# A change to a kernel

A Trainium2 kernel in Tile for eight cores. Each change is traced through the code before it is run; then its result is given, and at the end why.

## The inputs

From the reference program:

~~~python
D_MODEL = 1024
BATCH = 1
SEQ = 256
DEPTH = 2
N_HEADS = 16
QK_NOPE_DIM = 64
QK_ROPE_DIM = 32
QK_DIM = QK_NOPE_DIM + QK_ROPE_DIM
V_HEAD_DIM = 64
Q_LORA_RANK = 384
KV_LORA_RANK = 256
ROPE_THETA = 10000.0
Q_BLOCK = 128
HYENA_WIDTH = 1024
HYENA_ORDER = 2
SHORT_CONV_WIDTH = 3
FILTER_EMB_DIM = 33
FILTER_HIDDEN = 64
DECAY_TARGET = 1e-2
FAST_DECAY_PCT = 0.3
SLOW_DECAY_PCT = 1.5
N_EXPERTS = 16
EC_CAPACITY_FACTOR = 2
EXPERT_FF = 1408
N_BRANCHES = 2
RMS_EPS = 1e-6
COL_Q = 0
COL_KV = COL_Q + Q_LORA_RANK
COL_KROPE = COL_KV + KV_LORA_RANK
COL_HYENA = COL_KROPE + QK_ROPE_DIM
COL_GATE = COL_HYENA + (HYENA_ORDER + 1) * HYENA_WIDTH
IN_COLS = COL_GATE + N_BRANCHES * D_MODEL
kernel_name = "hybrid_mla_hyena_ec_moe_encoder"
~~~

The reference program's inputs, by name, type and shape, before any split over the cores:

~~~text
x: bfloat16 [1, 256, 1024]
norm1_w: bfloat16 [2, 1024]
w_in: bfloat16 [2, 1024, 5792]
q_a_norm_w: bfloat16 [2, 384]
w_q_b: bfloat16 [2, 384, 1536]
kv_a_norm_w: bfloat16 [2, 256]
w_kv_b: bfloat16 [2, 256, 2048]
q_norm_w: bfloat16 [2, 96]
k_norm_w: bfloat16 [2, 96]
short_conv_w: bfloat16 [2, 3, 3072]
short_conv_b: bfloat16 [2, 3072]
filt_w1: bfloat16 [2, 33, 64]
filt_b1: bfloat16 [2, 64]
filt_freq1: bfloat16 [2, 64]
filt_w2: bfloat16 [2, 64, 64]
filt_b2: bfloat16 [2, 64]
filt_freq2: bfloat16 [2, 64]
filt_w3: bfloat16 [2, 64, 2048]
filt_skip: bfloat16 [2, 2, 1024]
w_attn_branch: bfloat16 [2, 1024, 1024]
w_hyena_branch: bfloat16 [2, 1024, 1024]
w_out: bfloat16 [2, 1024, 1024]
norm2_w: bfloat16 [2, 1024]
router_w: bfloat16 [2, 1024, 16]
expert_w_gate: bfloat16 [2, 16, 1024, 1408]
expert_w_up: bfloat16 [2, 16, 1024, 1408]
expert_w_down: bfloat16 [2, 16, 1408, 1024]
~~~

## The kernel

This version passes the check below. Parts that the changes do not touch are left out, as marked.

~~~python
import math
from contextlib import ExitStack
import ml_dtypes
import numpy as np
import concourse.bass as bass
from concourse import mybir
BF = mybir.dt.bfloat16
F32 = mybir.dt.float32
F16 = mybir.dt.float16
ACT = mybir.ActivationFunctionType
ALU = mybir.AluOpType
AX = mybir.AxisListType
NCORE = 8
ALLC = ("core_a", "core_b", "hbm")
S, D, L = 256, 1024, 2
NLAT = 672
COL_HY, COL_GATE = 672, 3744
FF = 1408
NF = 384
EPS = 1e-6
NR = 8
UNIT = 11264
XS = 1.0 / 16.0
# ... lines 24 to 51 left out
    to = t + S // 2
# ... lines 53 to 71 left out
    tt = pos / S
# ... lines 73 to 80 left out
def kernel(tc, ins, outs):
    nc = tc.nc
    V, A, G, T, SY = nc.vector, nc.scalar, nc.gpsimd, nc.tensor, nc.sync
# ... lines 84 to 95 left out
    with ExitStack() as es:
        cst = es.enter_context(tc.sbuf_pool(name="cst", bufs=1))
        tiny = es.enter_context(tc.sbuf_pool(name="tiny", bufs=1))
        mp = es.enter_context(tc.sbuf_pool(name="mp", bufs=1))
        pools = {k: es.enter_context(tc.psum_pool(name=k, bufs=n)) for k, n in (("ps", 4), ("ph", 3), ("pf", 1))}
        def pst(shape, dt=F32, name="pst", pool="ps"):
            return pools[pool].tile(shape, dt, name=name, tag=pool)
        def at_(off, shape, dt, name):
            return mp.tile(shape, dt, name=name, tag=name, offset=off)
        O_XT, O_B1, O_B3, O_B4, O_B5, O_T = 0, 4096, 8192, 12288, 16384, 20480
        O_HS1, O_TB = 52256, 56352
        O_RING = O_TB + UNIT
        O_AW = O_RING + NR * UNIT
        O_F = O_RING + (NR - 1) * UNIT
        NOSYNC = mybir.DependencyInfo(mybir.DependencyClass.NoSync, mybir.DependencyReason.DATA)
        SYNC = mybir.DependencyInfo(mybir.DependencyClass.Sync, mybir.DependencyReason.DATA)
        feats = cst.tile([33, 256], F32, name="feats")
        G.dma_start(out=feats[:], in_=feats_d[:, :])
        fw1 = cst.tile([33, L, 64], BF, name="fw1")
        G.dma_start(out=fw1[:], in_=ins["filt_w1"].rearrange("l k n -> k l n"))
# ... lines 116 to 126 stand in the diff
        A.dma_start(out=ch[:, 0:144], in_=ch_d[:, 0:144])
        for i, nm in enumerate(("filt_b1", "filt_freq1", "filt_b2", "filt_freq2")):
            A.dma_start(out=fvb[:, i : i + 1], in_=ins[nm].rearrange("l (p u) -> (l p) u", u=1))
        identb = cb[:, 0:128]
        ident = ch[:, 0:128]
        ones = ch[:, 128:144]
        Fz16 = ch[:, 144:912].rearrange("p (n f) -> p n f", n=2)
        Gi16 = ch[:, 912:1936].rearrange("p (k t) -> p k t", k=4)
        cf = cst.tile([128, cf_np.shape[1]], F32, name="cf")
# ... lines 136 to 140 left out
        AWL = (
# ... lines 142 to 145 left out
            ("wgt", [128, 8, 2, 128]),
            ("wab", [128, 8, 128]),
            ("whb", [128, 8, 128]),
            ("wo", [128, 8, 128]),
        )
        aw = [{}, {}]
        def load(after, **kw):
            i = SY.dma_start(**kw)
# ... lines 154 to 160 stand in the diff
                    off = O_AW + 2 * UNIT
                if nm in names:
                    t = at_(off, shape, BF, f"{nm}_{l}")
                    aw[l][nm] = t
                    if nm == "wlat":
                        for h in range(2):
                            load(after, out=t[:, 4 * h : 4 * h + 4], in_=wi[:, 4 * h : 4 * h + 4, 0:NLAT])
                    elif nm in ("why", "wgt"):
                        c0 = COL_HY if nm == "why" else COL_GATE
                        for q in range(shape[2]):
                            load(after, out=t[:, :, q, :], in_=wi[:, :, bass.ds(pid * 128 + (c0 + q * 1024), 128)])
                    elif nm in ("wqb", "wkvb"):
# ... lines 173 to 179 stand in the diff
        slots = [ring + [O_TB] + AW2 + [O_B3], ring[3:8] + [O_TB] + AW2 + ring[0:3] + [O_B3]]
        mw = [[{}, {}], [{}, {}]]
        halved = {}
        def moe_load(l, us, after=None, halves=(0, 1)):
            for u in us:
                e, k = divmod(u, 6)
                off = slots[l][u]
                d = mw[l][e]
                nm = f"mw{l}_{u}"
                if k < 4:
# ... lines 190 to 196 stand in the diff
                        h = 2 * halves[0]
                        load(after, out=t[:, h : h + 2], in_=wv[:, h : h + 2])
                        halved[nm] = t
                    for i in range(4):
                        d[kn, c0 + i] = t[:, i]
                else:
                    h = k - 4
                    t = at_(off, [128, 11, 512], BF, nm)
                    load(after, out=t[:], in_=ins["expert_w_down"][l, e].rearrange("(p c) n -> p c n", c=11)[:, :, h * 512 : h * 512 + 512])
                    d["wd", h] = t
        attn_load(0, [nm for nm, _ in AWL[:5]])
        SY.dma_start(out=cf[:], in_=cf_d[:, :])
        qkn = cst.tile([128, 2, L * 96], BF, name="qkn")
        SY.dma_start(out=qkn[:, 0], in_=ins["q_norm_w"].rearrange("l d -> (l d)").partition_broadcast(128))
        SY.dma_start(out=qkn[:, 1], in_=ins["k_norm_w"].rearrange("l d -> (l d)").partition_broadcast(128))
        scw = cst.tile([128, L * 4, 3], BF, name="scw")
        SY.dma_start(out=scw[:, 0:6], in_=ins["short_conv_w"].rearrange("l j (q c) -> c (l j) q", q=3)[bass.ds(pid * 128, 128)])
# ... lines 214 to 222 stand in the diff
        cl = at_(O_TB, [128, cl_np.shape[1]], F32, "cl")
        Fz32 = cl[:, 0:768].rearrange("p (n f) -> p n f", n=2)
        Gi32 = cl[:, 768:1792].rearrange("p (k t) -> p k t", k=4)
        SY.dma_start(out=cl[:], in_=cl_d[:, :])
        SY.dma_start(out=ch[:, 144:], in_=ch_d[:, 144:])
        attn_load(0, [nm for nm, _ in AWL[5:]])
        fw2 = cst.tile([128, 64], BF, name="fw2")
        G.dma_start(out=fw2[:], in_=ins["filt_w2"].rearrange("l k n -> (l k) n"))
        fw3 = cst.tile([128, 2, 128], BF, name="fw3")
        G.dma_start(out=fw3[:], in_=ins["filt_w3"].rearrange("l k (o c) -> (l k) o c", o=2)[:, :, bass.ds(pid * 128, 128)])
        dec = cst.tile([128, 2, 128], F32, name="dec")
        G.dma_start(out=dec[:], in_=dec_d[bass.ds(pid, 1)].rearrange("o p n c -> (o p) n c"))
        skip = cst.tile([1, L, 2, 128], BF, name="skip")
        G.dma_start(out=skip[:], in_=ins["filt_skip"].rearrange("(u l) o c -> u l o c", u=1))
        FS = at_(O_F, [128, 5632], F16, "FS")
        def fs_(o, shape, dt=F32):
            n = int(np.prod(shape[1:])) * (2 if dt == F32 else 1)
            v = FS[0 : shape[0], o // 2 : o // 2 + n]
            if dt == F32:
                v = v.bitcast(F32)
            if len(shape) == 3:
                v = v.rearrange("p (a b) -> p a b", a=shape[1])
# ... lines 245 to 258 stand in the diff
            for _ in range(n):
# ... lines 260 to 280 stand in the diff
        def rstd_of(parts, o):
            rs_n[0] += 1
            k = o.shape[1]
            v, hv, y = (tn([128, 8], nm)[:, 0:k] for nm in ("rsv", "rsh", "rsy"))
            ti = tn([128, 8], "rsi", I32)[:, 0:k]
            for sl, ssq_ap, n, eps in parts:
                V.tensor_scalar(out=v[:, sl], in0=ssq_ap, scalar1=1.0 / n, scalar2=eps, op0=ALU.mult, op1=ALU.add)
            V.tensor_scalar(out=ti, in0=v.bitcast(I32), scalar1=1, scalar2=None, op0=ALU.logical_shift_right)
            V.tensor_scalar(out=y.bitcast(I32), in0=ti, scalar1=-1.0, scalar2=float(0x5F375A86), op0=ALU.mult, op1=ALU.add)
# ... lines 290 to 295 left out
        def mlp(order):
            w1f, w2f, w3f = fs_(3072, [33, 128]), fs_(3584, [128, 128]), fs_(4096, [128, 256])
            v, kq, h1, h2 = (fs_(5120 + 1024 * i, [128, 256]) for i in range(4))
# ... lines 299 to 305 left out
            V.tensor_copy(out=w3f, in_=fw3[:].rearrange("p o c -> p (o c)"))
            hin, wm, kk = feats[:], w1f, 33
            for i in range(2):
                p = pst([128, 256], name=f"mlp{i}", pool="pf")
                mi = T.matmul(p[:], lhsT=wm[:kk, :], rhs=hin[:kk, :], start=True, stop=True)
                tc.add_manual_dep(mi.ins, order.ins.name, NOSYNC)
                V.tensor_scalar(out=v, in0=p[:], scalar1=fv[:, 2 * i : 2 * i + 1], scalar2=fv[:, 2 * i + 1 : 2 * i + 2], op0=ALU.add, op1=ALU.mult)
                V.tensor_scalar(out=kq, in0=v, scalar1=12582912.0, scalar2=-12582912.0, op0=ALU.add, op1=ALU.add)
                V.tensor_tensor(out=v, in0=v, in1=kq, op=ALU.subtract)
                h = (h1, h2)[i]
# ... lines 316 to 322 stand in the diff
            for n in range(2):
# ... lines 324 to 330 stand in the diff
                op=ALU.mult,
            )
            A.activation(out=ha, in_=hd, func=ACT.Abs)
            pn = pst([128, 512], name=f"hn{l}", pool="pf")
            for n in range(2):
                T.matmul(pn[0:1, 256:512], lhsT=ones[:, 0:1], rhs=ha[:, n], start=(n == 0), stop=(n == 1))
            for o in range(2):
                for n in range(2):
                    T.matmul(pn[:, o : o + 1], lhsT=ha[:, n, o * 128 : o * 128 + 128], rhs=ones[:, 0:1], start=(n == 0), stop=(n == 1))
            rnT = tiny.tile([128, 2], F32, name=f"rnT{l}")
            V.reciprocal(out=rnT[:], in_=pn[:, 0:2])
            V.tensor_tensor(out=rn[0:1], in0=pn[0:1, 256:512], in1=skip[:, l].rearrange("u o c -> u (o c)"), op=ALU.mult)
# ... lines 343 to 355 stand in the diff
        for _ in range(14):
            T.matmul(w0[:], lhsT=zt[:, 0:128], rhs=zt[:], start=True, stop=True)
        xT = at_(O_XT, [128, 8, 256], BF, "xT_in")
        for h in range(2):
# ... lines 360 to 372 stand in the diff
            V.tensor_tensor(out=sq[:, 3:8], in0=xT[:, 3:8], in1=xT[:, 3:8], op=ALU.mult)
            p = pst([128, 2], name=f"ssq{nm}")
            for tt in range(2):
                for c in range(8):
                    T.matmul(p[:, tt : tt + 1], lhsT=sq[:, c, tt * 128 : tt * 128 + 128], rhs=ones[:, 0:1], start=(c == 0), stop=(c == 7))
            s = tiny.tile([128, 2], F32, name=f"s{nm}")
# ... lines 379 to 385 stand in the diff
            hp = l == 0
            DT = F32 if hp else F16
            idt = identf if hp else ident
            xw = at_(O_B1, [128, 8, 256], F16, f"xw{l}")
            for c in range(8):
                if hp or c % 3 == 2:
                    xi = A.activation(out=xw[:, c], in_=xT[:, c], func=ACT.Copy, scale=n1f[:, l, c : c + 1])
                else:
                    xi = V.tensor_scalar(out=xw[:, c], in0=xT[:, c], scalar1=n1f[:, l, c : c + 1], scalar2=None, op0=ALU.mult)
# ... lines 395 to 400 left out
            np_ = len(xws)
            s1 = norm_stats(xT, f"a{l}", EPS if hp else EPS * XS * XS, O_B3)
            if l == 0:
                mlp_out = mlp(xt_i)
            lsl = [pst([128, 256], name=f"lat{l}{m}", pool=("ps", "ph")[m // 3])[:] for m in range(5)]
            lat_is = []
# ... lines 407 to 443 left out
            q_ps = pst([128, 2, 192], name=f"q{l}")
            for tt in range(2):
                for m in range(3):
                    for i, ll in enumerate(lats):
                        T.matmul(q_ps[:, tt], lhsT=ll[:, m, tt * 128 : tt * 128 + 128], rhs=a["wqb"][:, m], start=(m == 0 and i == 0), stop=(m == 2 and i == np_ - 1))
            kv_ps = pst([128, 2, 2, 128], name=f"kv{l}")
            for tt in range(2):
                for m in range(2):
# ... lines 452 to 458 stand in the diff
            sp = pst([128, 256], name=f"s1b{l}", pool="ph")
            for tt in range(2):
                T.transpose(sp[:, tt * 128 : tt * 128 + 128], s1x[:, tt], identf)
            S1B = at_(O_H + 6176, [128, 256], F32, f"S1B{l}")
            A.copy(out=S1B[:], in_=sp[:])
            uP = at_(O_H, [128, 3, 258], DT, f"uP{l}")
            V.tensor_scalar(out=uP[:, :, 0::257], in0=S1B[:, 0:6].rearrange("p (q e) -> p q e", q=3), scalar1=0.0, scalar2=None, op0=ALU.mult)
            uc = at_(O_H + 3104, [128, 3, 256], DT, f"uc{l}")
            scwf = tiny.tile([128, 4, 3], F32, name=f"scwf{l}")
            for ci in (
                V.tensor_copy(out=scwf[:, 0:3], in_=scw[:, 3 * l : 3 * l + 3]),
                V.tensor_copy(out=scwf[:, 3], in_=scw[:, 6 + l]),
# ... lines 471 to 477 stand in the diff
                    for i, xx in enumerate(xws):
                        ui = T.matmul(p[:], lhsT=a["why"][:, c, q], rhs=xx[:, c], start=(c == 0 and i == 0), stop=(c == 7 and i == np_ - 1))
                ut_i = V.tensor_tensor(out=uP[:, q, 1:257], in0=p[:], in1=S1B[:], op=ALU.mult)
                A.activation(out=uc[:, q], in_=uP[:, q, 1:257], func=ACT.Identity, scale=scwf[:, 1, q : q + 1], bias=scwf[:, 3, q : q + 1])
# ... lines 482 to 488 stand in the diff
                    A.copy(out=ucT[:, :, q], in_=utq[:])
                Fz, Gi = (Fz32, Gi32) if hp else (Fz16, Gi16)
                z = ucT[:, :, 0]
                for n in range(2):
                    zp = pst([96, 4, 128], name=f"zf{l}{n}", pool="ph")
                    for m in range(4):
                        for tt in range(2):
                            T.matmul(zp[:, m], lhsT=Fz[:, tt, m * 96 : m * 96 + 96], rhs=z[:, tt], start=(tt == 0), stop=(tt == 1))
                    H = flt[l][0][:, :, n * 128 : n * 128 + 128]
                    m1 = at_(O_H + 3104, [96, 4, 128], DT, f"m1{l}{n}")
                    m2 = at_(O_H + 7200, [96, 4, 128], DT, f"m2{l}{n}")
                    V.tensor_tensor(out=m1[:], in0=zp[:], in1=H[:, 0:4], op=ALU.mult)
                    V.tensor_tensor(out=m2[:, 0:2], in0=zp[:, 2:4], in1=H[:, 4:6], op=ALU.mult)
                    V.tensor_tensor(out=m2[:, 2:4], in0=zp[:, 0:2], in1=H[:, 6:8], op=ALU.mult)
                    ys = [m1, m2]
                    if hp:
# ... lines 505 to 510 stand in the diff
                        yq = pst([128, 2, 128], name=f"yj{l}{n}", pool="ph")
                        yps[1] = yq[:, 1]
                    for k, yy in enumerate(ys):
# ... lines 514 to 527 stand in the diff
                vv = at_(O_T + 15872, [128, 2, 2, 64], F16, f"vv{l}")
                qkf = qk[:].rearrange("p n h c -> p (n h) c")
                r8 = tiny.tile([128, 8], F32, name=f"r8{l}")
                for tt in range(2):
                    A.activation(out=qk[:, tt, 0:2].rearrange("p h c -> p (h c)"), in_=q_ps[:, tt], func=ACT.Copy, scale=sA[:, 0, tt : tt + 1])
                    V.tensor_scalar(out=qk[:, tt, 2:4, 0:64], in0=kv_ps[:, tt, :, 0:64], scalar1=sA[:, 1, tt : tt + 1], scalar2=None, op0=ALU.mult)
                    V.tensor_scalar(out=qk[:, tt, 2:4, 64:96], in0=kr_ps[:, tt].unsqueeze(1).broadcast_to([128, 2, 32]), scalar1=s1[:, tt : tt + 1], scalar2=None, op0=ALU.mult)
                for tt in range(2):
                    A.activation(out=qks[:, 4 * tt : 4 * tt + 4], in_=qkf[:, 4 * tt : 4 * tt + 4], func=ACT.Square)
                    V.tensor_reduce(out=r8[:, 4 * tt : 4 * tt + 4], in_=qks[:, 4 * tt : 4 * tt + 4], axis=AX.X, op=ALU.add)
# ... lines 538 to 540 left out
                scale = 96 ** -0.5
                for j in range(2):
                    sl = qk[:, :, 2 * j : 2 * j + 2]
                    wv = qkn[:, j, l * 96 : l * 96 + 96].unsqueeze(1).unsqueeze(1).broadcast_to([128, 2, 2, 96])
# ... lines 545 to 573 left out
                for i, qsrc in enumerate(qkbs):
                    qkT = at_((O_T + 5120, O_T + 10752)[i], [96, 4, 256], F16, f"qkTs{l}{i}")
                    for jj in range(2):
                        qkT_ps = pst([96, 2, 256], F16, name=f"qkT{l}{i}{jj}")
                        for j in range(2):
                            for tt in range(2):
                                ti = T.transpose(qkT_ps[:, j, tt * 128 : tt * 128 + 128], qsrc[:, tt, 2 * jj + j], ident)
                                if i == 0 and jj == 0 and j == 0 and tt == 0:
                                    tc.add_manual_dep(ti.ins, ui.ins.name, NOSYNC)
# ... lines 583 to 588 left out
                atn = at_(O_T + 15360, [128, 2, 128], F16, f"at{l}")
# ... lines 590 to 608 left out
                for h in range(2):
                    pT_ps = pst([128, 2, 256], F16, name=f"pT{l}{h}")
                    for kt in range(2):
                        for tt in range(2):
                            T.transpose(pT_ps[:, kt, tt * 128 : tt * 128 + 128], pes[h][:, tt, kt * 128 : kt * 128 + 128], ident)
                    pT = at_(O_T + 2560 + 1024 * h, [128, 2, 256], F16, f"pTs{l}{h}")
                    V.tensor_copy(out=pT[:], in_=pT_ps[:])
                    o_ps = pst([128, 2, 64], name=f"o{l}{h}")
                    for tt in range(2):
# ... lines 618 to 690 stand in the diff
            for tt in range(2):
                for c in range(8):
                    li = T.matmul(lg_ps[:, tt], lhsT=xT[:, c, tt * 128 : tt * 128 + 128], rhs=rwn[:, l, c], start=(c == 0), stop=(c == 7))
            s2 = norm_stats(xT, f"m{l}", EPS * XS * XS, O_B1)
            lg = tiny.tile([128, 2, 18], F32, name=f"lgs{l}")
            V.tensor_tensor(out=lg[:], in0=lg_ps[:], in1=s2[:].unsqueeze(2).broadcast_to([128, 2, 18]), op=ALU.mult)
            nm = tiny.tile([128, 2], F32, name=f"nm{l}")
            V.tensor_reduce(out=nm[:], in_=lg[:, :, 2:18], axis=AX.X, op=ALU.max, negate=True)
            for tt in range(2):
                ex = A.activation(out=lg[:, tt], in_=lg[:, tt], func=ACT.Exp, bias=nm[:, tt : tt + 1])
# ... lines 701 to 710 left out
            for tt in range(2):
# ... lines 712 to 715 left out
                tc.add_manual_dep(xe.ins, ex.ins.name, NOSYNC)
            wl = warm(14, xi_, "ph")
            ars = [pst([128, 2, 256], name=f"ar{l}{k}", pool=("ps", "pf")[k]) for k in range(2)]
            for e in range(2):
                for ar in ars:
                    for tt in range(2):
                        ai = T.transpose(ar[:, e, tt * 128 : tt * 128 + 128], afb[:, tt * 2 + e], identf)
                        tc.add_manual_dep(ai.ins, wl.ins.name, NOSYNC)
# ... lines 724 to 729 left out
            for e in range(2):
# ... lines 731 to 734 left out
                for tt in range(2):
                    i = e * 2 + tt
                    V.tensor_scalar(out=P4[:, tt, 32 * e : 32 * e + 32], in0=io32[:, 0:32], scalar1=rk[:, 0, i : i + 1], scalar2=rk[:, 1, i : i + 1], op0=ALU.add, op1=ALU.is_equal)
            for e in range(2):
                V.tensor_copy(out=PG[:, :, e].rearrange("p t (q s) -> p t q s", q=4), in_=P4[:, :, 32 * e : 32 * e + 32].unsqueeze(2).broadcast_to([128, 2, 4, 32]))
            xss = []
            for e in range(2):
                xs_ps = pst([128, 8, 32], name=f"xs{l}{e}")
                for c in range(8):
# ... lines 744 to 750 stand in the diff
                for tt in range(2):
                    T.matmul(gt_ps[:, e : e + 1], lhsT=PG[:, tt, e], rhs=afh[:, tt, e : e + 1], start=(tt == 0), stop=(tt == 1))
            gt = tiny.tile([128, 2], F32, name=f"gts{l}")
            V.tensor_scalar(out=gt[:], in0=gt_ps[:], scalar1=0.5 * XS, scalar2=None, op0=ALU.mult)
            pt_ps = pst([64, 256], F16, name=f"pt{l}")
            for tt in range(2):
                T.transpose(pt_ps[:, tt * 128 : tt * 128 + 128], P4[:, tt], ident)
            pt = at_(O_M + 25600, [64, 256], F16, f"pts{l}")
            A.copy(out=pt[:], in_=pt_ps[:])
            PT = at_(O_M + 4096, [64, 8, 256], F16, f"PT{l}")
            with tc.collective(replica_groups=groups, shared_outs=[PT[:]], sems=1) as cc:
                (recv,) = cc.sems
                cc.remote_dma_broadcast_einops(PT[:], pt[:], remote_sem=recv, repeat="R p t -> S p R t")
                cc.wait_inc(recv, 16, acquire=[PT[:]])
            osb = at_(O_M + 12288, [64, 8, 128], F16, f"osb{l}")
            hts = []
            for e in range(2):
                m = mw[l][e]
                pl = ("ph", "ps")[e]
# ... lines 770 to 786 left out
            for e in range(2):
# ... lines 788 to 792 left out
                for q in range(4):
                    src = ops[q // 2][32 * q : 32 * q + 32, :].rearrange("p (s c) -> p s c", s=2)
                    sc_ap = gt[32 * q : 32 * q + 32, e : e + 1]
                    if q < 2:
                        ov = V.tensor_scalar(out=osb[32 * e : 32 * e + 32, 2 * q : 2 * q + 2, :], in0=src, scalar1=sc_ap, scalar2=None, op0=ALU.mult)
                    else:
                        A.activation(out=osb[32 * e : 32 * e + 32, 2 * q : 2 * q + 2, :], in_=src, func=ACT.Copy, scale=sc_ap)
            oR = at_(O_M + 16384, [64, 8, 128], F16, f"oR{l}")
            with tc.collective(replica_groups=groups, shared_outs=[oR[:]], sems=1) as cc:
                (recv,) = cc.sems
                cc.remote_dma_broadcast_einops(
                    oR[:], osb[:], remote_sem=recv, rearrange="R p S c -> S p R c"
                )
# ... lines 806 to 830 stand in the diff
                    A.mul(out=dst, in_=p[:], mul=1.0 / XS)
            (SY, A)[tt].dma_start(out=out[0, tt * 128 : tt * 128 + 128, :], in_=ob[:].rearrange("p q c -> p (q c)"))
~~~

## The check

Each version is built for the chip and then run in the instruction-level simulator with its race detector on. The run must end, and the outputs must be finite and agree with the reference within bounds. A version can fail by a data race, a semaphore race, a deadlock, NaN or inf, wrong values, a read of memory that it has not written, or a refusal by the build. The simulator fills memory that was never written with NaN and refuses most reads of bytes that still belong to an earlier tile. Tile gives a tile its slot at its first write; tiles of one tag take their slots in the order in which the code first writes them, while other ready work may be reordered; a deadlock over slots is found when the kernel is built. The race detector takes semaphore waits and drains, with what follows from them, as order. Queue order serves between TensorE's matmuls and transposes, except in the row-tile case below; on another engine it does not order a compute instruction's write after an earlier compute instruction's read, whatever the distance. It also counts as data races, when nothing orders them, two engines on one PSUM bank and 32-partition quadrant, reads included; two matmuls from different row tiles of one tiling mode into one bank and quadrant; and two Pool instructions in which different Q7 cores both read or both write the same 16 partitions, the cores being counted from each operand's start partition. A wait on an engine's compute instruction covers its earlier compute instructions. Most reads of SBUF or PSUM bytes last written under another tensor's name are refused, padding included.

## Change 1, to the kernel above

~~~diff
--- before.py
+++ after.py
@@ -116,11 +116,11 @@
         fvb = cst.tile([128, 4], BF, name="fvb")
         x_sb = at_(O_B5, [128, 2, 1024], BF, "x_sb")
         SY.dma_start(out=x_sb[:], in_=ins["x"][0].rearrange("(n p) d -> p n d", p=128))
-        n12 = cst.tile([128, 2, L, 8], BF, name="n12")
-        SY.dma_start(out=n12[:, 0], in_=ins["norm1_w"].rearrange("l (p c) -> p l c", c=8))
-        lan = cst.tile([128, 10], BF, name="lan")
-        SY.dma_start(out=lan[:, 0:6], in_=ins["q_a_norm_w"].rearrange("l (c p) -> p (l c)", p=128))
-        SY.dma_start(out=lan[:, 6:10], in_=ins["kv_a_norm_w"].rearrange("l (c p) -> p (l c)", p=128))
+        nl = cst.tile([42, 128], BF, name="nl")
+        r0 = 0
+        for nm, n in (("norm1_w", 16), ("norm2_w", 16), ("q_a_norm_w", 6), ("kv_a_norm_w", 4)):
+            SY.dma_start(out=nl[r0 : r0 + n], in_=ins[nm].rearrange("l (c p) -> (l c) p", p=128))
+            r0 += n
         cb = cst.tile([128, 128], BF, name="cb")
         A.dma_start(out=cb[:], in_=cb_d[:, :])
         ch = cst.tile([128, ch_np.shape[1]], F16, name="ch")
@@ -154,7 +154,7 @@
             if after is not None:
                 tc.add_manual_dep(i.ins, after.ins.name, SYNC)
         def attn_load(l, names, after=None):
-            wi = ins["w_in"][l].rearrange("(p c) n -> p c n", c=8)
+            wi = ins["w_in"][l].rearrange("(c p) n -> p c n", c=8)
             off = (O_AW, O_RING)[l]
             for nm, shape in AWL:
                 if l == 1 and nm == "wab":
@@ -173,7 +173,7 @@
                         load(after, out=t[:], in_=ins["w_q_b" if nm == "wqb" else "w_kv_b"][l].rearrange("(c p) n -> p c n", p=128))
                     else:
                         key = {"wab": "w_attn_branch", "whb": "w_hyena_branch", "wo": "w_out"}[nm]
-                        load(after, out=t[:], in_=ins[key][l].rearrange("(p c) n -> p c n", c=8))
+                        load(after, out=t[:], in_=ins[key][l].rearrange("(c p) n -> p c n", c=8))
                 off += 2 * int(np.prod(shape[1:]))
         ring = [O_RING + i * UNIT for i in range(NR)]
         AW2 = [O_AW, O_AW + UNIT]
@@ -190,7 +190,7 @@
                     key, kn = (("expert_w_gate", "wg"), ("expert_w_up", "wu"))[k // 2]
                     c0 = (k % 2) * 4
                     t = halved[nm] if nm in halved else at_(off, [128, 4, FF], BF, nm)
-                    wv = ins[key][l, e].rearrange("(p c) n -> p c n", c=8)[:, c0 : c0 + 4]
+                    wv = ins[key][l, e].rearrange("(c p) n -> p c n", c=8)[:, c0 : c0 + 4]
                     if len(halves) == 2:
                         load(after, out=t[:], in_=wv)
                     else:
@@ -214,9 +214,8 @@
         SY.dma_start(out=scw[:, 6:8], in_=ins["short_conv_b"].rearrange("l (q c) -> c l q", q=3)[bass.ds(pid * 128, 128)])
         x_own_b = cst.tile([128, 2, 128], BF, name="x_own_b")
         SY.dma_start(out=x_own_b[:], in_=ins["x"][0][:, bass.ds(pid * 128, 128)].rearrange("(n p) d -> p n d", p=128))
-        SY.dma_start(out=n12[:, 1], in_=ins["norm2_w"].rearrange("l (p c) -> p l c", c=8))
         rw = cst.tile([128, L, 8, 18], BF, name="rw")
-        rwv = ins["router_w"].rearrange("l (p c) e -> p l c e", c=8)
+        rwv = ins["router_w"].rearrange("l (c p) e -> p l c e", c=8)
         for l in range(L):
             SY.dma_start(out=rw[:, l, :, 2:18], in_=rwv[:, l])
             SY.dma_start(out=rw[:, l, :, 0:2], in_=rwv[:, l, :, bass.ds(pid * 2, 2)])
@@ -245,14 +244,15 @@
             return v
         Fh = fs_(0, [128, 2, 768], F16)
         G.dma_start(out=Fh.rearrange("p n f -> p (n f)"), in_=fh_d[:, :])
-        moe_load(0, range(NR - 2))
-        def gather16(src, dst):
+        moe_load(0, range(5))
+        moe_load(0, (6,), None, (0,))
+        def gather16(src, dst, pat="R p t -> S p R t"):
             with tc.collective(replica_groups=groups, shared_outs=[dst[:]], sems=1) as cc:
                 (recv,) = cc.sems
-                cc.remote_dma_broadcast_einops(dst[:], src[:], remote_sem=recv, repeat="R p c t -> S (R p) c t")
+                cc.remote_dma_broadcast_einops(dst[:], src[:], remote_sem=recv, repeat=pat)
                 cc.wait_inc(recv, 16, acquire=[dst[:]])
         wn_ = [0]
-        ev, lt = [None], [None]
+        ev = [None]
         def warm(n, after, pool="pf"):
             w = pst([128, 256], name=f"warm{wn_[0]}", pool=pool)
             wn_[0] += 1
@@ -260,21 +260,6 @@
                 i = T.matmul(w[:], lhsT=ident, rhs=Fz16[:, 0, 0:256], start=True, stop=True)
                 tc.add_manual_dep(i.ins, after.ins.name, NOSYNC)
             return i
-        def to16(src, name, off, pool="ps", fill=0):
-            r = at_(off, [16, 8, 256], F16, name) if isinstance(off, int) else off
-            for h in range(4):
-                p = pst([16, 2, 256], F16, name=f"{name}_p{h}", pool=pool)
-                for c2 in range(2):
-                    for tt in range(2):
-                        ti = T.transpose(p[:, c2, tt * 128 : tt * 128 + 128], src[:, tt, (h * 2 + c2) :: 8], ident)
-                if h % 2:
-                    ev[0] = V.tensor_copy(out=r[:, 2 * h : 2 * h + 2, :], in_=p[:])
-                else:
-                    A.copy(out=r[:, 2 * h : 2 * h + 2, :], in_=p[:])
-            lt[0] = ti
-            if fill:
-                warm(fill, ti)
-            return r
         rs_n = [0]
         def tn(shape, name, dt=F32, bufs=2):
             return tiny.tile(shape, dt, name=f"{name}_{rs_n[0]}", tag=name, bufs=bufs)
@@ -316,7 +301,7 @@
                 A.activation(out=h, in_=v, func=ACT.Sin, scale=6.283185)
                 hin, wm, kk = h, w2f, 128
             return h2, w3f
-        def filters(l, order, h2, w3f):
+        def filt_a(l, order, h2, w3f):
             hd = fs_(9216, [128, 2, 256])
             ha, rn, hb = fs_(5120, [128, 2, 256], F16), fs_(6144, [128, 256]), fs_(7168, [128, 2, 256], F16)
             p = pst([128, 2, 256], name=f"h3{l}", pool="pf")
@@ -324,7 +309,7 @@
                 mi = T.matmul(p[:, n, :], lhsT=h2[64 * l : 64 * l + 64, n * 128 : n * 128 + 128], rhs=w3f[64 * l : 64 * l + 64, :], start=True, stop=True)
                 if n == 0:
                     tc.add_manual_dep(mi.ins, order.ins.name, NOSYNC)
-            V.tensor_tensor(
+            hi = V.tensor_tensor(
                 out=hd.rearrange("p n (o c) -> p n o c", o=2),
                 in0=p[:].rearrange("p n (o c) -> p n o c", o=2),
                 in1=dec[:].unsqueeze(2).broadcast_to([128, 2, 2, 128]),
@@ -343,13 +328,15 @@
             V.tensor_tensor(out=hd[0:1, 1], in0=hd[0:1, 1], in1=rn[0:1], op=ALU.add)
             A.copy(out=hb, in_=hd)
             hst = at_((O_TB + 7168, O_HS1)[l], [96, 8, 256], F16, f"hs{l}")
-            for m in range(4):
+            return hi, hst, rnT, hb
+        def filt_b(l, fA, ms, order):
+            for m in ms:
                 p = pst([96, 2, 256], name=f"hs{l}{m}", pool="pf")
                 for m2 in range(2):
                     for n in range(2):
-                        T.matmul(p[:, m2], lhsT=Fh[:, n, (2 * m + m2) * 96 : (2 * m + m2 + 1) * 96], rhs=hb[:, n], start=(n == 0), stop=(n == 1))
-                A.copy(out=hst[:, 2 * m : 2 * m + 2, :], in_=p[:])
-            return hst, rnT
+                        mi = T.matmul(p[:, m2], lhsT=Fh[:, n, (2 * m + m2) * 96 : (2 * m + m2 + 1) * 96], rhs=fA[3][:, n], start=(n == 0), stop=(n == 1))
+                        tc.add_manual_dep(mi.ins, order.ins.name, NOSYNC)
+                A.copy(out=fA[1][:, 2 * m : 2 * m + 2, :], in_=p[:])
         zt = cst.tile([128, 256], BF, name="zt")
         zi = V.memset(zt[:], 0.0)
         w0 = pst([128, 256], name="warm_start", pool="pf")
@@ -360,13 +347,18 @@
             p = pst([128, 4, 256], BF, name=f"xTp{h}")
             for c4 in range(4):
                 for tt in range(2):
-                    xt_i = T.transpose(p[:, c4, tt * 128 : tt * 128 + 128], x_sb[:, tt, (h * 4 + c4) :: 8], identb)
+                    xt_i = T.transpose(p[:, c4, tt * 128 : tt * 128 + 128], x_sb[:, tt, (h * 4 + c4) * 128 : (h * 4 + c4 + 1) * 128], identb)
             if h == 0:
                 V.tensor_copy(out=xT[:, 0:4], in_=p[:])
             else:
                 A.copy(out=xT[:, 4:8], in_=p[:])
-        n1f = tiny.tile([128, L, 8], F32, name="n1f")
-        V.tensor_copy(out=n1f[:], in_=n12[:, 0])
+        nl_ps = pst([128, 42], BF, name="nl_ps", pool="ph")
+        T.transpose(nl_ps[:], nl[:], identb[0:42, 0:42])
+        nlT = cst.tile([128, 42], F32, name="nlT")
+        V.tensor_copy(out=nlT[:], in_=nl_ps[:])
+        n1f = nlT[:, 0:16].rearrange("p (l c) -> p l c", l=L)
+        n2f = nlT[:, 16:32].rearrange("p (l c) -> p l c", l=L)
+        lan = nlT[:, 32:42]
         def norm_stats(xT, nm, eps, off):
             sq = at_(off, [128, 8, 256], BF, f"sq{nm}")
             A.activation(out=sq[:, 0:3], in_=xT[:, 0:3], func=ACT.Square)
@@ -379,7 +371,7 @@
             rstd_of([(ALLS, p[:], D, eps)], s[:])
             return s
         flt = [None, None]
-        x_own = cst.tile([128, 2, 128], F32, name="x_own")
+        x_own = cst.tile([128, 256], F32, name="x_own")
         rwn = cst.tile([128, L, 8, 18], F16, name="rwn")
         for l in range(L):
             a = aw[l]
@@ -452,7 +444,9 @@
                     for i, ll in enumerate(lats):
                         kv_i = T.matmul(kv_ps[:, tt].rearrange("p h c -> p (h c)"), lhsT=ll[:, 3 + m, tt * 128 : tt * 128 + 128], rhs=a["wkvb"][:, m], start=(m == 0 and i == 0), stop=(m == 1 and i == np_ - 1))
             if l == 0:
-                flt[0] = filters(0, lat_is[4], *mlp_out)
+                fA = filt_a(0, lat_is[4], *mlp_out)
+                filt_b(0, fA, range(4), lat_is[4])
+                flt[0] = fA[1:]
             O_H = O_T + 16384
             s1x = at_(O_H + 7200, [128, 2, 128], F32, f"s1x{l}")
             V.tensor_copy(out=s1x[:], in_=s1[:].unsqueeze(2).broadcast_to([128, 2, 128]))
@@ -471,7 +465,8 @@
             ):
                 tc.add_manual_dep(ci.ins, ll_i.ins.name, NOSYNC)
             V.tensor_tensor(out=scwf[:, :, 1:3], in0=scwf[:, :, 1:3], in1=flt[l][1][:].unsqueeze(1).broadcast_to([128, 4, 2]), op=ALU.mult)
-            ucT = at_(O_B5, [128, 2, 3, 128], DT, f"ucT{l}")
+            ah16 = at_(O_XT, [128, 2, 256], F16, f"ah16_{l}")
+            ucT = at_(O_B5, [128, 2, 2, 128], DT, f"ucT{l}")
             for q in range(3):
                 p = pst([128, 256], name=f"u{l}{q}", pool="ph")
                 for c in range(8):
@@ -482,7 +477,7 @@
                 V.scalar_tensor_tensor(out=uc[:, q], in0=uP[:, q, 0:256], scalar=scwf[:, 0, q : q + 1], in1=uc[:, q], op0=ALU.mult, op1=ALU.add)
                 V.scalar_tensor_tensor(out=uc[:, q], in0=uP[:, q, 2:258], scalar=scwf[:, 2, q : q + 1], in1=uc[:, q], op0=ALU.mult, op1=ALU.add)
             def conv():
-                for q in range(3):
+                for q in range(2):
                     utq = pst([128, 2, 128], DT, name=f"ut{l}{q}", pool="ph")
                     for tt in range(2):
                         T.transpose(utq[:, tt], uc[:, q, tt * 128 : tt * 128 + 128], idt)
@@ -505,6 +500,12 @@
                         yb = at_(O_H + 9248, [96, 4, 128], DT, f"yb{l}{n}")
                         V.tensor_tensor(out=yb[:], in0=m1[:], in1=m2[:], op=ALU.add)
                         ys = [yb]
+                    if n == 1:
+                        yp = pst([128, 256], name=f"yi{l}{n}", pool="ph")
+                        for k, yy in enumerate(ys):
+                            for m in range(4):
+                                T.matmul(yp[:], lhsT=yy[:, m], rhs=Gi[0:96, m], start=(k == 0 and m == 0), stop=(k == len(ys) - 1 and m == 3))
+                        return V.tensor_tensor(out=ah16[:, 1], in0=yp[:], in1=uc[:, 2], op=ALU.mult)
                     yp = pst([128, 2, 128], name=f"yi{l}{n}", pool="ph")
                     yps = [yp[:, tt] for tt in range(2)]
                     if not hp:
@@ -514,14 +515,12 @@
                         for tt in range(2):
                             for m in range(4):
                                 T.matmul(yps[tt], lhsT=Gi[0:96, m, tt * 128 : tt * 128 + 128], rhs=yy[:, m], start=(k == 0 and m == 0), stop=(k == len(ys) - 1 and m == 3))
-                    zt = at_(O_H + 11296 + 1024 * n, [128, 2, 128], DT if n == 0 else F16, f"z{l}{n}")
+                    z = at_(O_H + 11296, [128, 2, 128], DT, f"z{l}{n}")
                     if hp:
-                        V.tensor_tensor(out=zt[:], in0=yp[:], in1=ucT[:, :, n + 1], op=ALU.mult)
+                        V.tensor_tensor(out=z[:], in0=yp[:], in1=ucT[:, :, 1], op=ALU.mult)
                     else:
                         for tt in range(2):
-                            V.tensor_tensor(out=zt[:, tt], in0=yps[tt], in1=ucT[:, tt, n + 1], op=ALU.mult)
-                    z = zt
-                return z
+                            V.tensor_tensor(out=z[:, tt], in0=yps[tt], in1=ucT[:, tt, 1], op=ALU.mult)
             def attention():
                 qk = at_(O_T + 7680, [128, 2, 4, 96], F32, f"qk{l}")
                 qks = at_(O_T + 10752, [128, 8, 96], F32, f"qks{l}")
@@ -618,73 +617,76 @@
                         for kt in range(2):
                             T.matmul(o_ps[:, tt], lhsT=pT[:, kt, tt * 128 : tt * 128 + 128], rhs=vv[:, kt, h], start=(kt == 0), stop=(kt == 1))
                     V.tensor_tensor(out=atn[:, :, h * 64 : h * 64 + 64], in0=o_ps[:], in1=rs[:, h].unsqueeze(2).broadcast_to([128, 2, 64]), op=ALU.mult)
-                return atn
+                at_ps = pst([128, 256], F16, name=f"atp{l}")
+                for tt in range(2):
+                    ti = T.transpose(at_ps[:, tt * 128 : tt * 128 + 128], atn[:, tt], ident)
+                return V.tensor_copy(out=ah16[:, 0], in_=at_ps[:]), ti
             if l == 0:
-                z = conv()
-                atn = attention()
+                conv()
+                ev[0], lt = attention()
             else:
-                atn = attention()
-                z = conv()
+                ev[0], lt = attention()
+                conv()
+            th = at_(O_H + 13344, [128, 2, 256], F32, f"th{l}")
             g_ps = pst([128, 2, 256], name=f"g{l}", pool="pf")
-            for tt in range(2):
+            for q in range(2):
                 for c in range(8):
                     for i, xx in enumerate(xws):
-                        T.matmul(g_ps[:, tt], lhsT=xx[:, c, tt * 128 : tt * 128 + 128], rhs=a["wgt"][:, c].rearrange("p q n -> p (q n)"), start=(c == 0 and i == 0), stop=(c == 7 and i == np_ - 1))
-            s1h = tiny.tile([128, 2], F32, name=f"s1h{l}")
-            V.tensor_scalar(out=s1h[:], in0=s1[:], scalar1=0.5, scalar2=None, op0=ALU.mult)
-            th = at_(O_H + 13344, [128, 2, 2, 128], F32, f"th{l}")
-            for tt in range(2):
-                A.activation(out=th[:, tt].rearrange("p b n -> p (b n)"), in_=g_ps[:, tt], func=ACT.Tanh, scale=s1h[:, tt : tt + 1])
-            ahT = at_(O_B3, [128, 16, 256], F16, f"ahT{l}")
-            ah16 = at_(O_XT, [16, 16, 256], F16, f"ah16_{l}")
-            for k, (src, pl) in enumerate(((z, "ph"), (atn, "ps"))):
-                o = 8 if src is z else 0
-                to16(src, f"r{l}{k}", ah16[:, o : o + 8], pl, fill=14 * k * l)
-            gather16(ah16, ahT)
+                        gi = T.matmul(g_ps[:, q], lhsT=a["wgt"][:, c, q], rhs=xx[:, c], start=(c == 0 and i == 0), stop=(c == 7 and i == np_ - 1))
+            V.tensor_tensor(out=th[:], in0=g_ps[:], in1=S1B[:].unsqueeze(1).broadcast_to([128, 2, 256]), op=ALU.mult)
+            A.activation(out=th[:], in_=th[:], func=ACT.Tanh, scale=0.5)
+            ahT = at_(O_B3, [128, 8, 2, 256], F16, f"ahT{l}")
+            gather16(ah16, ahT, "R p b t -> S p R b t")
             if l == 0:
-                moe_load(0, (6,), ev[0])
+                fA = filt_a(1, lt, *mlp_out)
+                moe_load(0, (6,), fA[0], (1,))
+                xop = pst([128, 256], BF, name="xop", pool="ph")
+                for tt in range(2):
+                    ci = T.transpose(xop[:, tt * 128 : tt * 128 + 128], x_own_b[:, tt], identb)
+                    tc.add_manual_dep(ci.ins, ui.ins.name, NOSYNC)
+                for ci in (
+                    V.tensor_scalar(out=x_own[:], in0=xop[:], scalar1=XS, scalar2=None, op0=ALU.mult),
+                    V.tensor_tensor(out=rwn[:], in0=rw[:], in1=n2f.unsqueeze(3).broadcast_to([128, L, 8, 18]), op=ALU.mult),
+                ):
+                    tc.add_manual_dep(ci.ins, ut_i.ins.name, NOSYNC)
             else:
                 moe_load(1, (6,), ev[0])
+                warm(14, lt)
+            mg = at_(O_H + 7200, [128, 2, 256], F32, f"mg{l}")
+            for b, wn in enumerate(("wab", "whb")):
+                br = pst([128, 256], name=f"br{l}{b}", pool=("ps", "ph")[b])
+                for c in range(8):
+                    bi = T.matmul(br[:], lhsT=a[wn][:, c], rhs=ahT[:, c, b], start=(c == 0), stop=(c == 7))
+                V.scalar_tensor_tensor(out=mg[:, b], in0=th[:, b], scalar=1.0, in1=br[:], op0=ALU.add, op1=ALU.mult)
+            mgb = at_(O_H + 9248, [128, 256], F16, f"mgb{l}")
+            ev[0] = V.tensor_tensor(out=mgb[:], in0=mg[:, 0], in1=mg[:, 1], op=ALU.add)
+            mT = at_(O_B5, [128, 8, 256], F16, f"mT{l}")
+            gather16(mgb, mT)
             if l == 0:
-                flt[1] = filters(1, lt[0], *mlp_out)
-            aT, hT = ahT[:, 0:8], ahT[:, 8:16]
-            if l == 0:
-                for ci in (
-                    V.tensor_scalar(out=x_own[:], in0=x_own_b[:], scalar1=XS, scalar2=None, op0=ALU.mult),
-                    V.tensor_tensor(out=rwn[:], in0=rw[:], in1=n12[:, 1].unsqueeze(3).broadcast_to([128, L, 8, 18]), op=ALU.mult),
-                ):
-                    tc.add_manual_dep(ci.ins, ut_i.ins.name, NOSYNC)
-            br = pst([128, 2, 2, 128], name=f"br{l}")
-            for b, (src, wn) in enumerate(((aT, "wab"), (hT, "whb"))):
-                for tt in range(2):
-                    for c in range(8):
-                        bi = T.matmul(br[:, b, tt], lhsT=src[:, c, tt * 128 : tt * 128 + 128], rhs=a[wn][:, c], start=(c == 0), stop=(c == 7))
-            mg = at_(O_H + 7200, [128, 2, 2, 128], F32, f"mg{l}")
-            for b in range(2):
-                V.scalar_tensor_tensor(out=mg[:, b], in0=th[:, :, b], scalar=1.0, in1=br[:, b], op0=ALU.add, op1=ALU.mult)
-            mgb = at_(O_H + 9248, [128, 2, 128], F16, f"mgb{l}")
-            V.tensor_tensor(out=mgb[:], in0=mg[:, 0], in1=mg[:, 1], op=ALU.add)
-            mT = at_(O_B5, [128, 8, 256], F16, f"mT{l}")
-            gather16(to16(mgb, f"m16_{l}", O_XT, fill=14), mT)
-            if l == 0:
-                moe_load(0, (7,), ev[0], (0,))
+                moe_load(0, (8,), ev[0], (0,))
+                filt_b(1, fA, range(2), bi)
+                warm(8, bi)
             else:
                 moe_load(1, (7,), ev[0], (0,))
-            wop = pst([128, 2, 128], name=f"wo{l}")
-            for tt in range(2):
-                for c in range(8):
-                    wi_ = T.matmul(wop[:, tt], lhsT=mT[:, c, tt * 128 : tt * 128 + 128], rhs=a["wo"][:, c], start=(c == 0), stop=(c == 7))
-            xob = at_(O_H + 9760, [128, 2, 128], F16, f"xob{l}")
-            V.scalar_tensor_tensor(out=xob[:], in0=wop[:], scalar=0.5 * XS, in1=x_own[:], op0=ALU.mult, op1=ALU.add)
+                warm(14, bi)
+            wop = pst([128, 256], name=f"wo{l}")
+            for c in range(8):
+                wi_ = T.matmul(wop[:], lhsT=a["wo"][:, c], rhs=mT[:, c], start=(c == 0), stop=(c == 7))
+            xob = at_(O_H + 9760, [128, 256], F16, f"xob{l}")
+            ev[0] = V.scalar_tensor_tensor(out=xob[:], in0=wop[:], scalar=0.5 * XS, in1=x_own[:], op0=ALU.mult, op1=ALU.add)
             xT = at_(O_XT, [128, 8, 256], F16, f"xTm{l}")
-            gather16(to16(xob, f"x16_{l}", O_B1, fill=18), xT)
+            gather16(xob, xT)
             if l == 0:
-                moe_load(0, (7,), ev[0], (1,))
-                moe_load(0, (8, 9, 10, 11), ev[0])
+                moe_load(0, (8,), ev[0], (1,))
+                filt_b(1, fA, range(2, 4), wi_)
+                flt[1] = fA[1:]
+                moe_load(0, (7, 9, 5, 10, 11), ev[0])
                 attn_load(1, ("wab", "whb", "wo"), ev[0])
+                warm(8, wi_)
             else:
                 moe_load(1, (7,), ev[0], (1,))
                 moe_load(1, (8, 9, 10, 11), ev[0])
+                warm(18, wi_)
             V.scalar_tensor_tensor(out=x_own[:], in0=wop[:], scalar=0.5 * XS, in1=x_own[:], op0=ALU.mult, op1=ALU.add)
             O_M = O_T
             lg_ps = pst([128, 2, 18], name=f"lg{l}")
@@ -744,7 +746,7 @@
                     for tt in range(2):
                         T.matmul(xs_ps[:, c], lhsT=xn[:, tt, c], rhs=P4[:, tt, 32 * e : 32 * e + 32], start=(tt == 0), stop=(tt == 1))
                 xs = at_(O_M + 24576 + 512 * e, [128, 8, 32], F16, f"xss{l}{e}")
-                V.tensor_tensor(out=xs[:], in0=xs_ps[:], in1=n12[:, 1, l].unsqueeze(2).broadcast_to([128, 8, 32]), op=ALU.mult)
+                V.tensor_tensor(out=xs[:], in0=xs_ps[:], in1=n2f[:, l].unsqueeze(2).broadcast_to([128, 8, 32]), op=ALU.mult)
                 xss.append(xs)
             gt_ps = pst([128, 2], name=f"gt{l}")
             for e in range(2):
@@ -806,25 +808,24 @@
                 cc.wait_inc(recv, 16, acquire=[oR[:]])
             if l == 0:
                 attn_load(1, ("wqb", "wkvb", "wgt"), ov)
-            dp = pst([128, 2, 128], name=f"dp{l}")
-            for tt in range(2):
-                for r in range(8):
-                    di = T.matmul(dp[:, tt], lhsT=PT[:, r, tt * 128 : tt * 128 + 128], rhs=oR[:, r], start=(r == 0), stop=(r == 7))
-            xoc = at_(O_M + 31232, [128, 2, 128], F16, f"xoc{l}")
-            V.tensor_tensor(out=xoc[:], in0=dp[:], in1=x_own[:], op=ALU.add)
+            dp = pst([128, 256], name=f"dp{l}")
+            for r in range(8):
+                di = T.matmul(dp[:], lhsT=oR[:, r], rhs=PT[:, r], start=(r == 0), stop=(r == 7))
+            xoc = at_(O_M + 31232, [128, 256], F16, f"xoc{l}")
+            ev[0] = V.tensor_tensor(out=xoc[:], in0=dp[:], in1=x_own[:], op=ALU.add)
             xT = at_(O_XT, [128, 8, 256], F16, f"xTe{l}")
-            gather16(to16(xoc, f"y16_{l}", O_B1, fill=10), xT)
+            gather16(xoc, xT)
+            warm(10, di)
             if l == 0:
                 moe_load(1, range(0, 6), ev[0])
-            if l == 0:
                 V.tensor_tensor(out=x_own[:], in0=dp[:], in1=x_own[:], op=ALU.add)
         for tt in range(2):
-            ob = at_((O_B3, O_B4)[tt], [128, 128, 8], BF, f"ob{tt}")
+            ob = at_((O_B3, O_B4)[tt], [128, 8, 128], BF, f"ob{tt}")
             for h in range(2):
                 p = pst([128, 4, 128], F16, name=f"fin{tt}{h}", pool=("ps", "ph")[h])
                 for c in range(4):
                     T.transpose(p[:, c], xT[:, 4 * h + c, tt * 128 : tt * 128 + 128], ident)
-                dst = ob[:, :, 4 * h : 4 * h + 4].rearrange("p q c -> p c q")
+                dst = ob[:, 4 * h : 4 * h + 4]
                 if h == 0:
                     V.tensor_scalar(out=dst, in0=p[:], scalar1=1.0 / XS, scalar2=None, op0=ALU.mult)
                 else:
~~~

### Trace

1. The diff, in order.
- Norm weights go into `nl` [42,128], four row DMAs; `n12` and `lan` tiles go.
- `attn_load`, `moe_load` and the router view change from `(p c)` to `(c p)`.
- Early loads become units 0 to 4 and half of 6; `gather16` takes a pattern; `to16` goes.
- `filters` splits into `filt_a` and `filt_b` (tag `pf`, tiles `FS`, `hst`).
- `xT` transposes take contiguous chunks; `nl_ps` (tag `ph`) gives `nlT`.
- `x_own` becomes [128,256]; `ah16` moves up, at `O_XT`; `ucT` shrinks to two of three q.
- `conv` transposes q 0 and 1 only and, at n=1, reads `uc[:, 2]` straight.
- `attention` transposes into `ah16[:, 0]`; gates, branches, `wop` and `dp` are computed feature-major.
- Load order of units 5 to 9 changes; `ob` becomes [128,8,128].

2. Does the feature order agree everywhere? `x_sb[:, tt, (h * 4 + c4) * 128 : ...]` puts feature c*128+p at partition p, chunk c. The weights with `(c p)` match. After a gather, "R p t -> S p R t" puts core R's 128 channels in chunk R, and core R owns columns `pid * 128`. For core 3, channel 5 is feature 389, chunk 3, partition 5, and weight row 389 lies in the same place. Output `ob` q,c is feature q*128+c. This agrees.

3. Norm vectors: rows are 16+16+6+4 = 42. `T.transpose(nl_ps[:], nl[:], identb[0:42, 0:42])` has K=42 and a bf16 output of [128,42], an even count with unit step, so every pair fills an aligned word. All rows of `nl` are written before the read. `n1f` columns 0:16 in (l c) order match `n1f[:, l, c : c + 1]`. `lan` keeps its columns, 6 for q then 4 for kv. Its consumers are in lines left out.

4. Shapes of the new matmuls. `br`: lhsT [128,128], rhs `ahT[:, c, b]` [128,256], output 1 KiB, one bank. `dp`: lhsT `oR[:, r]` [64,128], rhs `PT[:, r]` [64,256]; r runs 0..7 with start at 0 and stop at 7. `g_ps` [128,2,256] fills a 2 KiB bank, two groups in succession: the second `first_mm` clears bits after the first group has ended, and the PSUM page states that bits are cleared, not data. `th` multiplies by `S1B`, the rstd broadcast over channels by token, then takes tanh of half. This is the old gate transposed.

5. `xop`: two transposes of `x_own_b` give [c,t], scaled by XS into `x_own`; that write precedes `xob`. The `NOSYNC` edges go to `ui` and `ut_i`, both earlier in the code. Closed.

6. Weight slots. Unit 6 sits at ring[6], which no printed earlier tile uses. Unit 7 is ring[7] = `O_F`, held by `FS`; its load now follows `filt_b(1, fA, range(2, 4), wi_)`, the last reader of `FS`. Unit 8 is at `O_TB`, held by `cl` and `hs0`, both last read in layer 0's convolution; its load comes after the merge. The two halves of unit 8 use `halved` for the second call. `hs1` spans 52256 to 56352, which is `O_TB`. No clash among these.

7. Tag `pf` has one buffer. Layer 0 order: `g`, `h31`, `hn1`, `hs10`, `hs11`, a warm tile, `hs12`, `hs13`, a warm tile. `hs10` waits on `bi`, which needs the first gather, and nothing in that gather needs a later `pf` tile. No cycle there.

8. `ah16` at `O_XT`, 1024 bytes: its first write is in `conv` or `attention`, after `xT` has been turned into `xw`. The printed later readers use `xws` instead. `S1B` at `O_H + 6176`..7200 now lives until `th`: does anything land on it? `m2` starts at 7200 and `m1` in fp32 ends at 3104+2048 = 5152. It is untouched.

9. `uc` now lives longer. It is `at_(O_H + 3104, [128, 3, 256], DT, ...)`: in fp32 bytes 3104 to 6176. Formerly the three transposes into `ucT` were its last reads, and then `m1` came at the same start: `at_(O_H + 3104, [96, 4, 128], DT, ...)`, bytes 3104 to 5152. That line is unchanged. The new last read of `uc` is `V.tensor_tensor(out=ah16[:, 1], in0=yp[:], in1=uc[:, 2], op=ALU.mult)` at n=1.

10. Is the overlap only apparent, as `uc[:, 2]` holds bytes 5152 to 6176 and `m1` stops at 5152? In layer 1, fp16, `uc[:, 2]` is 4128 to 4640 and `m1` ends at 4128. So no byte that is still read is overwritten. But `uc` is a single tile of 3072 bytes; its slot is released as a whole, after all its accessors. `m1` gets its slot at its first write, which overlaps two thirds of that slot.

11. Follow it through in layer 0. First write of `m1` (n=0): `V.tensor_tensor(out=m1[:], in0=zp[:], in1=H[:, 0:4], ...)` needs `uc` released. Release of `uc` needs the n=1 product with `uc[:, 2]`. That product reads `yp`, accumulated from `ys`, the n=1 `yb`, which needs n=1 `m1` and, through `z`, n=0 `m1`. So the first `m1` waits for a release that waits for it: a cycle. Layer 1 repeats it with `ys = [m1, m2]`. No reordering breaks it, since every link is a data or slot dependency.

12. Other new long lives: `ucT[:, :, 1]` is read at n=0 from `O_B5`, which nothing takes until `mT`. `mgb` at 9248..9760 and `xob` at 9760..10272 lie above `mg` (7200..9248), and `yb` is dead by then.

13. Weighing: layouts, shapes, PSUM groups and weight slots agree. The one fault met is the slot cycle between `uc` and `m1`, certain on every schedule if slots are owned by whole tiles; the doubt is whether the pool tracks the bytes of an offset tile more finely, in which case the exact fit in step 10 would let it run. The forecast is a deadlock found at the build.

Verdict before the run: it deadlocks (chance of passing: 30 in 100).

### Result

The version deadlocked.

~~~text
concourse.bass_interp.DeadlockException: Deadlock detected!
Tile m100_647 (needed by I-649, InstTensorTensor from kernel.py::495) is waiting for a slot of tag 'm100' (without tag= or offset=, a tile's tag is its name) of pool 'mp' (bufs=1); live tiles on the bytes of that tag's free slots: uc0_560.
Tile wlat_1_1254 (needed by I-1255, InstDMACopy from kernel.py::153) is waiting for a slot of tag 'wlat_1' (without tag= or offset=, a tile's tag is its name) of pool 'mp' (bufs=1); live tiles on the bytes of that tag's free slots: mw0_0_187.
Tile why_1_1257 (needed by I-1258, InstDMACopy from kernel.py::153) is waiting for a slot of tag 'why_1' (without tag= or offset=, a tile's tag is its name) of pool 'mp' (bufs=1); live tiles on the bytes of that tag's free slots: mw0_0_187, mw0_1_189.
If tiles on the same bytes must be live at the same time, give one of them other bytes, for example with offset= or a larger ring window.
Core 0, ins I-650, InstTensorTensor from kernel.py::496 deadlocked waiting for instruction I-649, InstTensorTensor from kernel.py::495 to start in instruction I-650
Core 0, ins I-651, InstTensorTensor from kernel.py::497 deadlocked waiting for instruction I-649, InstTensorTensor from kernel.py::495 to start in instruction I-651
Core 0, ins I-651, InstTensorTensor from kernel.py::497 deadlocked waiting for instruction I-650, InstTensorTensor from kernel.py::496 to start in instruction I-651
Core 0, ins I-653, InstTensorTensor from kernel.py::501 deadlocked waiting for instruction I-650, InstTensorTensor from kernel.py::496 to complete in instruction I-653
Core 0, ins I-653, InstTensorTensor from kernel.py::501 deadlocked waiting for instruction I-649, InstTensorTensor from kernel.py::495 to complete in instruction I-653
Core 0, ins I-653, InstTensorTensor from kernel.py::501 deadlocked waiting for instruction I-651, InstTensorTensor from kernel.py::497 to complete in instruction I-653
[cut]
~~~

## Trying a fix

Steps 9 to 11 found it: `m100` (I-649) waits on `uc0`, whose new last read, `uc[:, 2]` at n=1, depends on `m100`. The repair needs 2048 bytes for `m1` clear of `uc`; `uP`, 3096 bytes at `O_H`, is already finished when `conv` starts multiplying.

~~~diff
--- before.py
+++ after.py
@@ -491,5 +491,5 @@
                             T.matmul(zp[:, m], lhsT=Fz[:, tt, m * 96 : m * 96 + 96], rhs=z[:, tt], start=(tt == 0), stop=(tt == 1))
                     H = flt[l][0][:, :, n * 128 : n * 128 + 128]
-                    m1 = at_(O_H + 3104, [96, 4, 128], DT, f"m1{l}{n}")
+                    m1 = at_(O_H, [96, 4, 128], DT, f"m1{l}{n}")
                     m2 = at_(O_H + 7200, [96, 4, 128], DT, f"m2{l}{n}")
                     V.tensor_tensor(out=m1[:], in0=zp[:], in1=H[:, 0:4], op=ALU.mult)
~~~

In fp32 `m1` now takes `O_H` to `O_H + 2048`, in fp16 half of that, inside `uP` and below `uc` at 3104. The reads of `uP` feed `uc`, which comes before the convolution, so no cycle remains there. The risks are an overlap declared in left-out attention lines, or a second lifetime, PSUM or value fault in this large change that the early deadlock hid. The other two waiting tiles look like consequences. Chance of passing: 70 in 100.

The patched version passed the check.

The run confirms that moving `m1` off the bytes of `uc` removes the deadlock, and that no second fault is behind it in the check; the patched version was not run on a chip. The patch cures the fault for the check and keeps all of change 1. It gives up little: the first `m1` now waits for the reads of `uP` for all three q, which do not depend on the convolution. The forecast's mention of left-out attention lines is a caution, not a guess that the patch rests on.

## Why change 1 failed

The deciding rule comes from the message: a tile waits while live tiles remain on the bytes of its slot, and a tile stays live as a whole until its last access. That the slice still to be read begins exactly where `m1` stops does not help.

Before change 1 the same shared start was safe, because three pairs of transposes, one pair for each q, were the last readers of `uc`; all of them came before `m1` in the code, and none of them needs it.

On a chip. The build stops while the instructions are being ordered, so no program exists and nothing reaches a chip.

The trace in hindsight. The forecast of a deadlock at the build was right. Steps 9 to 11 decided it.

The three transposes of step 9 are three pairs, one pair for each q. The byte ranges in steps 8 to 10 agree with a recount. Step 12 is wrong to list `ucT[:, :, 1]` among the new long lives: it was read at n=0 before change 1 too, and the last read of `ucT` has moved forward from n=1 to n=0. The list in step 7 is incomplete for layer 0: it starts at `g` and leaves out other `pf` tiles, such as `h30` before it and `ar01` after it.

The doubt in step 13, whether an offset tile's bytes are tracked more finely than the tile, is settled by the message: the whole of `uc` blocks `m1`. Layer 1's repeat of the cycle in step 11 was not shown on its own, as the failing build stopped in layer 0; the patched version passes in both layers. Steps 3 and 8 rest partly on left-out lines, the users of `lan` and the making of `xws`, and step 6 did not trace units 5, 9, 10 and 11; the pass of the patched version shows no fault there.

To carry over. When a change moves one slice of a multi-part tile to a later reader, take the whole tile as live until that reader, and check whether any tile on its bytes must be written before that reader can run.
